# Final layer-norm tail: re-dividing the second token tile's output columns among ScalarE, GpSimd and VectorE, with the two output stores resized to match

A Trainium2 kernel in raw Bass, reviewed for correctness before it was run.

## The reference

~~~python
import math
import jax, jax.numpy as jnp
from jax import lax
import numpy as np
D_MODEL = 1024
BATCH = 1
SEQ = 256
DEPTH = 1
MOBA_HEADS = 8
MOBA_HEAD_DIM = 64
MOBA_WIDTH = MOBA_HEADS * MOBA_HEAD_DIM
MOBA_BLOCK = 256
MOBA_TOPK = 3
MOBA_QCHUNK = 16
HGRN_HEADS = 4
HGRN_EXPAND = 128
HGRN_HEAD_DIM = 128
HGRN_WIDTH = HGRN_HEADS * HGRN_EXPAND
HGRN_CHUNK = 64
IN_SIZES = (MOBA_WIDTH, MOBA_WIDTH, MOBA_WIDTH,
            HGRN_WIDTH, HGRN_WIDTH, HGRN_WIDTH, HGRN_WIDTH,
            D_MODEL, D_MODEL)
IN_COLS = sum(IN_SIZES)
PEER_HEADS = 8
PEER_NKEYS = 128
PEER_EXPERTS = PEER_NKEYS * PEER_NKEYS
PEER_KEY_DIM = 128
PEER_HALF = PEER_KEY_DIM // 2
PEER_TOPK = 16
PEER_TOKEN_CHUNK = 512
DEEPNORM_ALPHA = (2.0 * DEPTH) ** 0.25
DEEPNORM_BETA = (8.0 * DEPTH) ** -0.25
LN_EPS = 1e-5
RMS_EPS = 1e-6
kernel_name = "hybrid_moba_hgrn2_peer_deepnorm_adaln"
F32 = jnp.float32
def layer_norm(x, g, b):
    xf = x.astype(F32)
    mu = jnp.mean(xf, -1, keepdims=True)
    var = jnp.mean(jnp.square(xf - mu), -1, keepdims=True)
    y = (xf - mu) * lax.rsqrt(var + LN_EPS)
    return (y * g.astype(F32) + b.astype(F32)).astype(x.dtype)
def alibi_slopes(n_heads):
    return jnp.exp2(-8.0 * jnp.arange(1, n_heads + 1, dtype=F32) / n_heads)
def moba_attention(q, k, v):
    B, S, H, dh = q.shape
    BS = MOBA_BLOCK
    nb = -(-S // BS)
    s_pad = nb * BS
    pad = ((0, 0), (0, s_pad - S), (0, 0), (0, 0))
    q = jnp.pad(q, pad).transpose(0, 2, 1, 3) * (dh ** -0.5)
    k = jnp.pad(k, pad).transpose(0, 2, 1, 3)
    v = jnp.pad(v, pad).transpose(0, 2, 1, 3)
    kb = k.reshape(B, H, nb, BS, dh)
    vb = v.reshape(B, H, nb, BS, dh)
    kmean = jnp.mean(kb.astype(F32), axis=3)
    gate = jnp.einsum('bhsd,bhnd->bhsn', q.astype(F32), kmean)
    qblk = jnp.arange(s_pad) // BS
    past = jnp.arange(nb)[None, :] < qblk[:, None]
    gate = jnp.where(past, gate, -jnp.inf)
    topk = min(MOBA_TOPK, nb)
    gval, gidx = lax.top_k(gate, topk)
    gvalid = jnp.isfinite(gval)
    slopes = alibi_slopes(H)
    bi = jnp.arange(B)[:, None, None, None]
    hi = jnp.arange(H)[None, :, None, None]
    offs = jnp.arange(BS)
    QC = MOBA_QCHUNK
    n_q = s_pad // QC
    def chunk(ci):
        p = ci * QC
        qc = lax.dynamic_slice_in_dim(q, p, QC, axis=2)
        idx = lax.dynamic_slice_in_dim(gidx, p, QC, axis=2)
        val = lax.dynamic_slice_in_dim(gvalid, p, QC, axis=2)
        qpos = p + jnp.arange(QC)
        j = p // BS
        k_own = lax.dynamic_index_in_dim(kb, j, axis=2, keepdims=False)
        v_own = lax.dynamic_index_in_dim(vb, j, axis=2, keepdims=False)
        dist_own = (qpos[:, None] - (j * BS + offs)[None, :]).astype(F32)
        s_own = (jnp.einsum('bhqd,bhkd->bhqk', qc, k_own).astype(F32)
                 - slopes[None, :, None, None] * dist_own[None, None])
        s_own = jnp.where(dist_own[None, None] >= 0, s_own, -jnp.inf)
        k_sel = kb[bi, hi, idx]
        v_sel = vb[bi, hi, idx]
        kpos_sel = idx[..., None] * BS + offs
        dist_sel = (qpos[None, None, :, None, None] - kpos_sel).astype(F32)
        s_sel = (jnp.einsum('bhqd,bhqnkd->bhqnk', qc, k_sel).astype(F32)
                 - slopes[None, :, None, None, None] * dist_sel)
        s_sel = jnp.where(val[..., None], s_sel, -jnp.inf)
        scores = jnp.concatenate([s_own, s_sel.reshape(B, H, QC, topk * BS)], axis=-1)
        probs = jax.nn.softmax(scores, axis=-1).astype(v.dtype)
        p_own = probs[..., :BS]
        p_sel = probs[..., BS:].reshape(B, H, QC, topk, BS)
        return (jnp.einsum('bhqk,bhkd->bhqd', p_own, v_own)
                + jnp.einsum('bhqnk,bhqnkd->bhqd', p_sel, v_sel))
    out = lax.map(chunk, jnp.arange(n_q))
    out = out.transpose(1, 0, 3, 2, 4).reshape(B, s_pad, H, dh)[:, :S]
    return out.reshape(B, S, H * dh)
def hgrn2(q, f_logit, i, g, lb, norm_g):
    B, S, _ = q.shape
    H, dk, dv, C = HGRN_HEADS, HGRN_EXPAND, HGRN_HEAD_DIM, HGRN_CHUNK
    nC = S // C
    def heads(t, d):
        return t.astype(F32).reshape(B, nC, C, H, d).transpose(0, 3, 1, 2, 4)
    lbf = lb.astype(F32)
    f = lbf + (1.0 - lbf) * jax.nn.sigmoid(f_logit.astype(F32))
    qh = heads(jax.nn.silu(q.astype(F32)), dk)
    kh = heads(1.0 - f, dk)
    lfh = heads(jnp.log(f), dk)
    vh = heads(i, dv)
    b = jnp.cumsum(lfh, axis=3)
    b_last = b[:, :, :, -1:, :]
    b_ref = b[:, :, :, C // 2:C // 2 + 1, :]
    a = jnp.einsum('bhntd,bhnsd->bhnts', qh * jnp.exp(b - b_ref), kh * jnp.exp(b_ref - b))
    causal = jnp.tril(jnp.ones((C, C), dtype=bool))
    a = jnp.where(causal, a, 0.0)
    o_intra = jnp.einsum('bhnts,bhnsv->bhntv', a, vh)
    ds = jnp.einsum('bhnsd,bhnsv->nbhdv', kh * jnp.exp(b_last - b), vh)
    decay = jnp.exp(b_last[:, :, :, 0, :]).transpose(2, 0, 1, 3)
    def step(state, inp):
        d, dsc = inp
        return d[..., None] * state + dsc, state
    s0 = jnp.zeros((B, H, dk, dv), F32)
    _, s_prev = lax.scan(step, s0, (decay, ds))
    o_inter = jnp.einsum('bhntd,nbhdv->bhntv', qh * jnp.exp(b), s_prev)
    o = (o_intra + o_inter).transpose(0, 2, 3, 1, 4).reshape(B, S, H, dv)
    o = o * lax.rsqrt(jnp.mean(o * o, axis=-1, keepdims=True) + RMS_EPS)
    o = o.reshape(B, S, H * dv) * norm_g.astype(F32) * jax.nn.silu(g.astype(F32))
    return o.astype(q.dtype)
def peer(h, wq, subkeys, u_tab, v_tab):
    B, S, D = h.shape
    T = B * S
    tc = math.gcd(T, PEER_TOKEN_CHUNK)
    H, K, NK = PEER_HEADS, PEER_TOPK, PEER_NKEYS
    hf = h.reshape(T // tc, tc, D)
    def chunk(xc):
        q = (xc @ wq).astype(F32).reshape(tc, H, 2, PEER_HALF)
        s = jnp.einsum('thpd,hpnd->thpn', q, subkeys.astype(F32))
        sv, si = lax.top_k(s, K)
        cand = (sv[:, :, 0, :, None] + sv[:, :, 1, None, :]).reshape(tc, H, K * K)
        cidx = (si[:, :, 0, :, None] * NK + si[:, :, 1, None, :]).reshape(tc, H, K * K)
        best, pos = lax.top_k(cand, K)
        eidx = jnp.take_along_axis(cidx, pos, axis=-1)
        gates = jax.nn.softmax(best, axis=-1)
        u = u_tab[eidx]
        act = jax.nn.gelu(jnp.einsum('td,thkd->thk', xc, u).astype(F32), approximate=False)
        w = (gates * act).astype(xc.dtype)
        return jnp.einsum('thk,thkd->td', w, v_tab[eidx])
    return lax.map(chunk, hf).reshape(B, S, D)
def setup_inputs(seed: int = 0) -> dict:
    key = jax.random.key(seed)
    ks = jax.random.split(key, 20)
    D, L = D_MODEL, DEPTH
    n = jax.random.normal
    return {
        'x': n(ks[0], (BATCH, SEQ, D), F32),
        'c': n(ks[1], (BATCH, D), F32),
        'w_ada': n(ks[2], (L, D, 6 * D), F32) * (0.5 * D ** -0.5),
        'b_ada': n(ks[3], (L, 6 * D), F32) * 0.01,
        'w_in': n(ks[4], (L, D, IN_COLS), F32) * D ** -0.5,
        'w_branch_a': n(ks[5], (L, MOBA_WIDTH, D), F32) * (MOBA_WIDTH ** -0.5 * DEEPNORM_BETA),
        'w_branch_b': n(ks[6], (L, HGRN_WIDTH, D), F32) * (HGRN_WIDTH ** -0.5 * DEEPNORM_BETA),
        'w_out': n(ks[7], (L, D, D), F32) * (D ** -0.5 * DEEPNORM_BETA),
        'hgrn_lb': 1.0 + 0.1 * n(ks[8], (L + 1, HGRN_WIDTH), F32),
        'hgrn_norm_g': 1.0 + 0.01 * n(ks[9], (L, HGRN_WIDTH), F32),
        'ln1_g': 1.0 + 0.01 * n(ks[10], (L, D), F32),
        'ln1_b': 0.01 * n(ks[11], (L, D), F32),
        'peer_wq': n(ks[12], (L, D, PEER_HEADS * PEER_KEY_DIM), F32) * D ** -0.5,
        'peer_subkeys': n(ks[13], (L, PEER_HEADS, 2, PEER_NKEYS, PEER_HALF), F32) * PEER_HALF ** -0.5,
        'peer_u': n(ks[14], (L, PEER_EXPERTS, D), F32) * D ** -0.5,
        'peer_v': n(ks[15], (L, PEER_EXPERTS, D), F32) * DEEPNORM_BETA,
        'ln2_g': 1.0 + 0.01 * n(ks[16], (L, D), F32),
        'ln2_b': 0.01 * n(ks[17], (L, D), F32),
    }
def reference(x, c, w_ada, b_ada, w_in, w_branch_a, w_branch_b, w_out, hgrn_lb, hgrn_norm_g,
              ln1_g, ln1_b, peer_wq, peer_subkeys, peer_u, peer_v, ln2_g, ln2_b):
    B, S, D = x.shape
    lb_all = jnp.cumsum(jax.nn.softmax(hgrn_lb.astype(F32), axis=0), axis=0)
    split_at = [int(v) for v in np.cumsum(IN_SIZES)[:-1]]
    for l in range(DEPTH):
        ada = jax.nn.silu(c) @ w_ada[l] + b_ada[l]
        sh1, sc1, gt1, sh2, sc2, gt2 = jnp.split(ada[:, None, :], 6, axis=-1)
        h = x * (1.0 + sc1) + sh1
        proj = h @ w_in[l]
        qa, ka, va, hq, hf, hi, hg, ga, gb = jnp.split(proj, split_at, axis=-1)
        mh = (B, S, MOBA_HEADS, MOBA_HEAD_DIM)
        ya = moba_attention(qa.reshape(mh), ka.reshape(mh), va.reshape(mh))
        yb = hgrn2(hq, hf, hi, hg, lb_all[l], hgrn_norm_g[l])
        mixed = (jax.nn.sigmoid(ga) * (ya @ w_branch_a[l])
                 + jax.nn.sigmoid(gb) * (yb @ w_branch_b[l]))
        x = layer_norm(DEEPNORM_ALPHA * x + gt1 * (mixed @ w_out[l]), ln1_g[l], ln1_b[l])
        h2 = x * (1.0 + sc2) + sh2
        y = peer(h2, peer_wq[l], peer_subkeys[l], peer_u[l], peer_v[l])
        x = layer_norm(DEEPNORM_ALPHA * x + gt2 * y, ln2_g[l], ln2_b[l])
    return x
_drawn_inputs = setup_inputs
def setup_inputs(seed=0):
    import zlib
    import numpy as np
    out = dict(_drawn_inputs(seed))
    spreads = {}
    factors = {'b_ada': 5.304,
     'hgrn_lb': 23.841,
     'hgrn_norm_g': 200.0,
     'ln1_g': 66.909,
     'ln1_b': 66.349,
     'ln2_g': 194.414,
     'ln2_b': 188.271,
     'w_branch_a': 2.78}
    for name, (base, spread) in spreads.items():
        noise = np.random.default_rng([zlib.crc32(name.encode()), seed]).standard_normal(out[name].shape)
        drawn = base * np.exp(spread * noise) if base else spread * noise
        out[name] = __import__('jax').numpy.asarray(drawn.astype(out[name].dtype))
    for name, factor in factors.items():
        out[name] = (out[name] * factor).astype(out[name].dtype)
    return out
~~~

## The kernel before

This version passed the check below.

Parts that the change does not touch are left out, as marked.

~~~python
from contextlib import ExitStack
import concourse.bass as bass
from concourse import mybir
P = 128
F32 = mybir.dt.float32
F32R = mybir.dt.float32r
U32 = mybir.dt.uint32
I32 = mybir.dt.int32
ALU = mybir.AluOpType
ACT = mybir.ActivationFunctionType
AX = mybir.AxisListType.X
T = 256
TT = T // P
D = 1024
KC = D // P
HEADS = 8
DH = 64
HG = 4
CH = 64
NCH = T // CH
NK = 128
PH = 8
TOPK = 16
ALPHA = 2.0 ** 0.25
LN_EPS = 1e-5
RMS_EPS = 1e-6
NEG = -3.0e38
FAR = 1.0e30
HF, HQ, HI, QA, KA, VA, HGATE, GA, GB = 0, 2, 4, 6, 8, 10, 12, 14, 18
BRANCH, WOUT, WQ, NA = 22, 26, 30, 34
NATURAL = set(range(HI, HI + 2)) | set(range(HGATE, HGATE + 2)) | set(range(VA, VA + 2)) | set(range(WOUT, WQ))
DVE_EVAC = set(range(HQ, HQ + 2)) | set(range(HGATE, HGATE + 2)) | set(range(BRANCH, WQ))
NG = NK // 2
RING = 4
FIRST = 8
FW = 256 * FIRST
UP = 2 * (NA - FIRST)
VP = UP + NK
QUAD = 4
SCORES_AFTER = (0, 8, 14)
NS = 16
TD = T - NS
T1 = TD - P
QUADS = P // NS
POOL_PIECES = 22
EXP_AFTER = (8, 16, 28, 37)
NORMAL_AT = 77
INDEX_AFTER = 39
OH = T1 // 4
OH_AT = [85 + 10 * n // 7 for n in range(OH)]
GATED_AT = [OH_AT[1] - 1] + [p + 1 for p in OH_AT[1:-2:2]]
GA_U = OH_AT[0] // 2
DOT_AT = [4 + 5 * c // 2 for c in range(NS)]
GELU_AT = DOT_AT[-1] + 1
ADD_AT = [GELU_AT + 8 + 3 * c for c in range(NS)]
SPLIT_AT = 101
X1_AT = 106
ZERO = 256
ZERO_DMAS = 16
POOL_ZEROS = 7
def taken(g):
    return sum(1 for p in OH_AT if p // 2 <= g)
ADA_W, ADA_SLOTS = 1024, 4
ADA_TILES = 3 * KC
CHUNK_SLOTS = 3
X_AT = 20
GT2_ROW, GT2_LOAD, GT2_SUM, GT2_ADD = 62, 70, 72, 112
G_ROWS = 4
ADDED = 2 * (WQ - FIRST) + 1
def lo_count(m):
    return m + 1 if m < ADDED else m
def used(b, h=1):
    return 2 * (b - FIRST) + h + 1
def evac_count(b):
    mine = b in DVE_EVAC
    return sum(1 for x in range(b + 1) if (x in DVE_EVAC) == mine)
ADA_PER_BLOCK = {9: 2, 10: 1, 11: 1, 12: 1, 13: 1, 14: 2, 15: 2, 16: 2, 17: 2, 18: 2, 20: 3, 21: 1, 22: 1, 23: 1, 27: 1, 28: 1}
assert sum(ADA_PER_BLOCK.values()) == ADA_TILES
def ada_at(b):
    first = sum(n for x, n in ADA_PER_BLOCK.items() if x < b)
    return list(range(first, first + ADA_PER_BLOCK.get(b, 0)))
def layer(nc, xT_d, x_d, c_d, ada1_d, ada3_d, w_ada_d, b_cols_d, b_ada_d, w1_d, ws_d, lb_d, norm_g_d, ln1_g_d, ln1_b_d, ln1_cols_d,
          keys_d, u_d, v_d, u_rows_d, ln2_g_d, ln2_b_d, x1_d, gates_d, out_d):
    with ExitStack() as ctx:
        base = nc.sbuf_base + (-nc.sbuf_base) % 64
        def sb(name, at, shape, dt=F32):
            return nc.alloc_sbuf_tensor_at(name, [P] + list(shape), dt, offset=base + 4 * at)
        def sem(name):
            return ctx.enter_context(nc.semaphore(name))
        raw = sb("raw", 0, [RING, 1024])
        w_hi = sb("w_hi", 4096, [RING, 1024], F32R)
        w_lo = sb("w_lo", 8192, [RING, 1024], F32R)
        a_hi = sb("a_hi", 12288, [KC, T], F32R)
        a_lo = sb("a_lo", 14336, [KC, T], F32R)
        SM, AR = 16384, 17344
# ... lines 96 to 128 left out
        bn = small("bn", TT * 4 * 6)
        mv = small("mv", TT * 2)
        std = small("std", TT)
        rstd = small("rstd", TT)
        shift1 = small("shift1", 1)
        shift = small("shift", 1)
# ... lines 135 to 210 left out
        W = sb("W", AR, [NK, TD])
# ... lines 212 to 225 left out
        gt2_b = sb("gt2_b", E0 + 2048, [D])
        ln2_g = sb("ln2_g", E0 + 3072, [D])
        ln2_b = sb("ln2_b", E0 + 4096, [D])
        z2 = sb("z2", E0 + 5120, [TT, D])
        ln1_g = sb("ln1_g", E0 + 7168, [D])
        ln1_b = sb("ln1_b", E0 + 8192, [D])
# ... lines 232 to 240 left out
        def bank(name):
            return ctx.enter_context(nc.psum_tensor(name, [P, 512], F32))
        pw = [bank("pw0"), bank("pw1")]
        pv_two = ctx.enter_context(nc.psum_tensor("pv", [P, 1024], F32))
        pv = [pv_two[:, 0:512], pv_two[:, 512:1024]]
        px_two = ctx.enter_context(nc.psum_tensor("px23", [P, 1024], F32))
# ... lines 247 to 304 left out
        x1_spilled = sem("x1_spilled")
        out_done = sem("out_done")
        score_done, score_used = sem("score_done"), sem("score_used")
        best_ready, gate_exp, gate_ready = sem("best_ready"), sem("gate_exp"), sem("gate_ready")
# ... lines 309 to 320 left out
        x1_back = sem("x1_back")
        var2_ready, std2_ready, rstd_ready, shift_ready, zn_ready, z2_scaled = (sem(s) for s in (
            "var2_ready", "std2_ready", "rstd_ready", "shift_ready", "zn_ready", "z2_scaled"))
        z2_ready = sem("z2_ready")
        block = ctx.enter_context(nc.Block())
# ... lines 326 to 333 left out
        def _(sp):
# ... lines 335 to 407 left out
                                 zero[:, :].unsqueeze(1).broadcast_to([P, NK * P // ZERO // ZERO_DMAS, ZERO])) \
                        .then_inc(gt1_bias_zero_landed, 16)
                if m == VP + 1:
                    sp.wait_ge(scattered, 16 * PH * TOPK)
                    sp.wait_ge(oh_used, OH)
                    for n in range(2):
                        load_gates(n)
                k = m - UP - 2 * INDEX_AFTER - 8
                if k == 0:
                    sp.wait_ge(sp_named, 1)
                    sp.wait_ge(gate_ready, 2 * TT)
                if 0 <= k < 2 * QUADS and k % 2 == 0:
                    q = slice(k // 2 * NS, (k // 2 + 1) * NS)
                    sp.dma_start(sp_idx[q, :], sp_place[T1:P, q]).then_inc(sp_landed, 16)
                if 0 <= k < 2 * QUADS and k % 2 == 1:
                    q = slice(k // 2 * NS, (k // 2 + 1) * NS)
                    sp.dma_start(sp_gate[q, :], gate[1][T1:P, :, :].rearrange("p h k -> p (h k)")[:, q]).then_inc(sp_landed, 16)
                r = m - VP
                if r >= 2 * G_ROWS and r % G_ROWS == 0:
                    load_gates(r // G_ROWS)
                if GT2_LOAD <= r < GT2_LOAD + 4 * KC and (r - GT2_LOAD) % 4 == 0:
                    k = (r - GT2_LOAD) // 4
                    if k == 0:
                        sp.wait_ge(piece_used, VP + GT2_ROW)
                    if k >= 2:
                        sp.wait_ge(gt2_summed, k - 1)
                    sp.dma_start(ada2[k % 2][:, :], w_ada_d[k * P:(k + 1) * P, 3 * D:4 * D]).then_inc(ada2_landed[k % 2], 16)
            for half in range(2):
                q = slice(half * 512, (half + 1) * 512)
                sp.wait_ge(z2_scaled, 2 * half + 2)
                sp.dma_start(out_d[0:P, q], z2[:, 0, q]).then_inc(out_done, 16)
            sp.wait_ge(z2_ready, 1)
            sp.dma_start(out_d[P:2 * P, 512:1024], z2[:, 1, 512:1024]).then_inc(out_done, 16)
            sp.wait_ge(z2_scaled, 5)
            sp.dma_start(out_d[P:2 * P, 0:512], z2[:, 1, 0:512]).then_inc(out_done, 16)
            sp.wait_ge(out_done, 64)
        @block.gpsimd
        def _(pool):
            n = [0]
            def link(ins):
                n[0] += 1
                ins.then_inc(pool_chain, 1)
                pool.wait_ge(pool_chain, n[0])
            def split_lo(m):
                pool.wait_ge(hi_ready, m + 1)
                nc.gpsimd.tensor_tensor(w_lo[:, m % RING], raw[:, m % RING], w_hi[:, m % RING].bitcast(F32), ALU.subtract) \
                    .then_inc(lo_ready, 1)
            nc.gpsimd.memset(zero[:, :], 0.0).then_inc(zero_ready, 1)
            nc.gpsimd.memset(ones_pp[:, :], 1.0)
            nc.gpsimd.memset(ones_col[:, :], 1.0).then_inc(consts, 1)
            link(nc.gpsimd.memset(ident[:, :], 0.0))
            nc.gpsimd.affine_select(out=ident[:, :], in_=ident[:, :], compare_op=ALU.not_equal, fill=1.0,
                                    base=0, pattern=[[-1, P]], channel_multiplier=1).then_inc(consts, 1)
            link(nc.gpsimd.iota(dist[:, 0:P].bitcast(I32), pattern=[[-1, P]], base=0, channel_multiplier=1))
            link(nc.gpsimd.iota(dist[:, P:3 * P].bitcast(I32), pattern=[[-1, 2 * P]], base=P, channel_multiplier=1))
            link(nc.gpsimd.tensor_copy(dist[:, :], dist[:, :].bitcast(I32)))
            link(nc.gpsimd.affine_select(out=dist[:, 0:P], in_=dist[:, 0:P], compare_op=ALU.is_ge, fill=FAR,
                                         base=0, pattern=[[-1, P]], channel_multiplier=1))
            nc.gpsimd.affine_select(out=dist[:, P:3 * P], in_=dist[:, P:3 * P], compare_op=ALU.is_ge, fill=FAR,
                                    base=P, pattern=[[-1, 2 * P]], channel_multiplier=1).then_inc(consts, 1)
            link(nc.gpsimd.iota(token[:, :].bitcast(I32), pattern=[[0, 1]], base=0, channel_multiplier=1))
            nc.gpsimd.tensor_copy(token[:, :], token[:, :].bitcast(I32))
            link(nc.gpsimd.iota(iota[:, :].bitcast(I32), pattern=[[1, P]], base=0, channel_multiplier=0))
            nc.gpsimd.tensor_copy(iota[:, :], iota[:, :].bitcast(I32)).then_inc(consts, 1)
            pool.wait_ge(mod1_ready, KC)
            link(nc.gpsimd.memset(scan_m[:, :], 1.0))
            nc.gpsimd.memset(scan_m[:, :].rearrange("p (n c) -> p n c", c=CH)[:, :, 0:1], 0.0).then_inc(consts, 1)
            nc.gpsimd.memset(aT[:, :, :, :], 0.0).then_inc(consts, 1)
            table = gates_d.rearrange("(n i f) o -> n i (f o)", i=P, n=ZERO_DMAS)
            def clear(first, last):
# ... lines 478 to 484 left out
            pool.wait_ge(aT_copied, TT)
            nc.gpsimd.affine_select(out=aT[:, :, :, :].rearrange("p a h t -> p (a h) t"),
                                    in_=aT[:, :, :, :].rearrange("p a h t -> p (a h) t"),
                                    compare_op=ALU.is_ge, fill=0.0, base=0,
# ... lines 489 to 500 left out
            for h in range(PH):
# ... lines 502 to 505 left out
                for k in range(TOPK):
                    nc.gpsimd.indirect_dma_start(gates_d, bass.IndirectOffsetOnAxis(ap=place[:, h, k:k + 1], axis=0),
                                                 gate[0][:, h, k:k + 1], None, compute_op=ALU.add).then_inc(scattered, 16)
            def fetch(table, x):
                nc.gpsimd.indirect_dma_start(sp_row[x % 2][:, :], None, table, bass.IndirectOffsetOnAxis(
                    ap=sp_idx[:, x % NS:x % NS + 1], axis=0)).then_inc(sp_row_landed[x % 2], 16)
            pool.wait_ge(scattered, 16 * TOPK * PH)
            pool.wait_ge(sp_landed, 32 * QUADS)
            pool.wait_ge(idxT_done, 2)
            pool.wait_ge(oh_used, OH)
            for c in range(NS):
                if c >= 2:
                    pool.wait_ge(sp_summed, c - 1)
                fetch(u_rows_d, c)
            pool.wait_ge(piece_used, VP + E_ROWS)
            pool.wait_ge(x1_spilled, 16)
            pool.dma_start(x1_b[:, :, :], x1_d.rearrange("(a p) n -> p a n", p=P)).then_inc(x1_back, 16)
            pool.dma_start(ln1_g[:, :], ln1_g_d.partition_broadcast(P)).then_inc(x1_back, 16)
            pool.dma_start(ln1_b[:, :], ln1_b_d.partition_broadcast(P)).then_inc(x1_back, 16)
            pool.dma_start(gt2_b[:, :], b_ada_d[0:1, 5 * D:6 * D].rearrange("a n -> (a n)").partition_broadcast(P)) \
                .then_inc(gt2_bias_landed, 16)
            pool.dma_start(ln2_g[:, :], ln2_g_d.partition_broadcast(P)).then_inc(end_landed, 16)
            pool.dma_start(ln2_b[:, :], ln2_b_d.partition_broadcast(P)).then_inc(end_landed, 16)
            pool.wait_ge(sp_summed, NS)
            v_rows = v_d.rearrange("j i d -> (j i) d")
            for c in range(NS):
                if c >= 2:
                    pool.wait_ge(sp_added, c)
                fetch(v_rows, NS + c)
            pool.wait_ge(end_landed, 32)
            for half in range(2):
                q = slice(half * 512, (half + 1) * 512)
                pool.wait_ge(zn_ready, half + 1)
                nc.gpsimd.tensor_tensor(z2[:, 0, q], z2[:, 0, q], ln2_g[:, q], ALU.mult).then_inc(z2_scaled, 1)
                pool.wait_ge(z2_scaled, 2 * half + 1)
                nc.gpsimd.tensor_tensor(z2[:, 0, q], z2[:, 0, q], ln2_b[:, q], ALU.add).then_inc(z2_scaled, 1)
            pool.wait_ge(zn_ready, 3)
            nc.gpsimd.tensor_tensor(z2[:, 1, 0:512], z2[:, 1, 0:512], ln2_b[:, 0:512], ALU.add).then_inc(z2_scaled, 1)
        @block.scalar
        def _(act):
            def copy(out, in_, **kw):
                return nc.scalar.activation(out, in_, ACT.Copy, **kw)
            def split_hi(m):
                act.wait_ge(raw_landed[m % RING], 16 * (m // RING + 1))
                if m >= RING:
                    act.wait_ge(piece_used, m - RING + 1)
                if m == ADDED:
                    copy(w_lo[:, m % RING], raw[:, m % RING], scale=-1.0).then_inc(neg_ready, 1)
                copy(w_hi[:, m % RING], raw[:, m % RING]).then_inc(hi_ready, 1)
            def take_query(r):
                act.wait_ge(piece_used, used(WQ + r))
                copy(qpT[:, 2 * r:2 * r + 2], pw[r % 2][:, :].rearrange("p (c t) -> p c t", c=2)).then_inc(act_took, 1)
            act.dma_start(lb_raw[:, :], lb_d).then_inc(lb_landed, 16)
            act.dma_start(b_cols[:, :], b_cols_d).then_inc(small_landed, 16)
            act.wait_ge(c_landed, 16)
            nc.scalar.activation(c_sig[:, :], c_col[:, :], ACT.Sigmoid).then_inc(c_sig_ready, 1)
            act.wait_ge(lb_max_ready, 1)
            nc.scalar.activation(lb_e[:, :], lb_e[:, :], ACT.Exp).then_inc(lb_e_ready, 1)
            def split_hi1(c, h):
                q = slice(h * FW // 2, (h + 1) * FW // 2)
                if c == 0 and h:
                    act.wait_ge(raw1_head_landed, 16)
                else:
                    act.wait_ge(raw1_landed[c % CHUNK_SLOTS], 16 * (c // CHUNK_SLOTS + 1))
                if c >= 2:
                    act.wait_ge(chunk_used, c - 1)
                copy(hi1[c % 2][:, q], raw1[c % CHUNK_SLOTS][:, q]).then_inc(hi1_ready, 1)
            for half in range(2):
                act.wait_ge(sc_row_done, half + 1)
                copy(sc_row[:, half * 512:(half + 1) * 512], (pw[0], px[0])[half][:, :]).then_inc(sc_row_ready, 1)
            for c in range(KC):
# ... lines 577 to 579 left out
                for out in (a_hi, xT):
                    last = nc.scalar.activation(out[:, c], xT[:, c], ACT.Identity, scale=mod1[:, 2 * c + 1:2 * c + 2],
                                                bias=mod1[:, 2 * c:2 * c + 1])
                last.then_inc(h_hi_ready, 1)
# ... lines 584 to 589 left out
            for e in range(FIRST):
# ... lines 591 to 599 left out
                else:
                    copy(qT[:, 2 * r:2 * r + 2], src[:, :].rearrange("p (c t) -> p c t", c=2), scale=DH ** -0.5).then_inc(act_took, 1)
            for b in range(FIRST + 2, NA):
                if b != WQ + 1:
# ... lines 604 to 628 left out
                if b == FIRST + 3:
                    act.wait_ge(d_ready, 2)
                    nc.scalar.activation(k_e[:, :], q_e[:, :], ACT.Exp, scale=-1.0).then_inc(act_chain, 1)
                    act.wait_ge(act_chain, 1)
                    nc.scalar.activation(q_e[:, :], q_e[:, :], ACT.Exp)
# ... lines 634 to 704 left out
                if e == WOUT + 3:
# ... lines 706 to 708 left out
                    def h2_columns(t, ks):
                        for k in ks:
                            last = nc.scalar.activation(h2f[:, k, t * P:(t + 1) * P], x1_columns(t, k),
                                                        ACT.Identity, scale=mod2[:, KC + k:KC + k + 1], bias=mod2[:, k:k + 1])
                        return last
                    def h2_hi(t, half):
# ... lines 715 to 718 left out
                    for half in range(2):
                        q = slice(half * 512, (half + 1) * 512)
                        nc.scalar.activation(x1[:, 0, q], x1[:, 0, q], ACT.Identity, scale=rstd[:, 0:1], bias=shift1[:, :]) \
                            .then_inc(xn_ready[0], 1)
                    act.wait_ge(mod2_ln_ready, 1)
# ... lines 724 to 763 left out
            def gated(n):
# ... lines 765 to 768 left out
                for y in range(4):
                    for x, part in enumerate((g_hi[:, :].bitcast(F32), g_lo)):
                        last = copy(oh_g[:, y, x], oh[:, 1, y].bitcast(F32), scale=part[:, t + y:t + y + 1])
                last.then_inc(oh_gated, 1)
            for g in range(NG):
# ... lines 774 to 804 left out
                        h = slice(n % 2 * 4, n % 2 * 4 + 4)
                        act.wait_ge(best_ready, n + 1)
                        if n == 3:
                            copy(ident_r[:, :], ident[:, :])
                            for wide, part in ((rep_hi, a_hi), (rep_lo, a_lo)):
                                copy(wide[:, :, :, :], part[:, :, TD:T].unsqueeze(2).broadcast_to([P, KC, QUADS, NS]))
                        nc.scalar.activation(gate[n // 2][:, h], gate[n // 2][:, h], ACT.Exp).then_inc(gate_exp, 1)
            for v in range(NK - RING):
                split_hi(VP + v + RING)
                split_w(v + RING)
                if v == SPLIT_AT:
                    act.wait_ge(sp_added, NS + 1)
                    copy(sel_r[:, P - 32:P], sel[:, :])
                    copy(sp_hi[:, :], sp_acc[:, :]).then_inc(sp_added, 1)
                if v == SPLIT_AT + 3:
                    act.wait_ge(gt2_summed, KC)
                    copy(ones_r[:, :], ones_pp[:, :])
                    copy(gt2_hi[:, :], gt2_acc[:, :]).then_inc(gt2_summed, 1)
                if v == GELU_AT:
                    act.wait_ge(sp_summed, NS)
                    nc.scalar.activation(sp_w[:, :], sp_w[:, :], ACT.Gelu).then_inc(sp_summed, 1)
            nc.scalar.activation(warm[:, :], ones_col[:, :], ACT.Sqrt)
            for t in range(TT):
                act.wait_ge(var2_ready, t + 1)
                nc.scalar.activation(std[:, t:t + 1], std[:, t:t + 1], ACT.Sqrt).then_inc(std2_ready, 1)
                if t == 0:
                    act.wait_ge(shift_ready, 1)
                    for half in range(2):
                        nc.scalar.activation(z2[:, 0, half * 512:(half + 1) * 512], px[half][:, :], ACT.Identity,
                                             scale=rstd[:, 0:1], bias=shift[:, :]).then_inc(zn_ready, 1)
                else:
                    act.wait_ge(rstd_ready, 1)
                    copy(z2[:, 1, 0:512], px[2][:, :], scale=rstd[:, 1:2]).then_inc(zn_ready, 1)
        @block.tensor
        def _(pe):
            def three(out, pairs, start=True, stop=True):
                for x, (lh, ll, rh, rl) in enumerate(pairs):
                    nc.tensor.matmul(out, lh, rh, start=start and x == 0, stop=False)
                    nc.tensor.matmul(out, lh, rl, start=False, stop=False)
                    last = nc.tensor.matmul(out, ll, rh, start=False, stop=stop and x == len(pairs) - 1)
                return last
            def weights(m):
                return w_hi[:, m % RING], w_lo[:, m % RING]
            def columns_piece(m, out, act_chunk=0, chunks=KC, cols=P, halves=None, x_hi=a_hi, x_lo=a_lo):
                hi, lo = (w.rearrange("p (k c) -> p k c", k=chunks) for w in weights(m))
                if halves is not None:
                    for half in range(2):
                        pe.wait_ge(h2_lo_ready, 2 * half + 2)
                        last = three(out, [(hi[:, k], lo[:, k], a_hi[:, k], a_lo[:, k])
                                           for k in range(half * KC // 2, (half + 1) * KC // 2)], start=half == 0, stop=half == 1)
                        if half == 0:
                            keep(3, pw[1])
                    last.then_inc(piece_used, 1)
                    return
                for c in range(cols // P):
                    q = slice(c * P, (c + 1) * P)
                    last = three(out[:, c * T:(c + 1) * T],
                                 [(hi[:, k, q], lo[:, k, q], x_hi[:, act_chunk + k], x_lo[:, act_chunk + k])
                                  for k in range(chunks)])
                last.then_inc(piece_used, 1)
            def rows_piece(b, h, x_hi, x_lo, late=False):
                hi, lo = (w.rearrange("p (k c) -> p k c", k=KC // 2) for w in weights(2 * (b - FIRST) + h))
                for t in range(TT):
                    q = slice(t * P, (t + 1) * P)
                    for ks in (range(2), range(2, 4)):
# ... lines 870 to 1181 left out
        def _(dve):
# ... lines 1183 to 1191 left out
            def split_lo(m):
                dve.wait_ge(hi_ready, m + 1)
                v.tensor_tensor(w_lo[:, m % RING], raw[:, m % RING], w_hi[:, m % RING].bitcast(F32), ALU.subtract).then_inc(lo_ready, 1)
            def sum_ada(t):
                dve.wait_ge(ada_landed[t % ADA_SLOTS], 16 * (t // ADA_SLOTS + 1))
# ... lines 1197 to 1207 left out
            def split_lo1(c, h):
                q = slice(h * FW // 2, (h + 1) * FW // 2)
                dve.wait_ge(hi1_ready, 2 * c + h + 1)
                if c >= 2:
                    dve.wait_ge(chunk_used, c - 1)
                v.tensor_tensor(lo1[c % 2][:, q], raw1[c % CHUNK_SLOTS][:, q], hi1[c % 2][:, q].bitcast(F32), ALU.subtract) \
                    .then_inc(lo1_ready, 1)
            def modulation(c):
# ... lines 1216 to 1224 left out
            def h_lo(c):
                dve.wait_ge(h_hi_ready, c + 1)
                v.tensor_tensor(a_lo[:, c], xT[:, c], a_hi[:, c].bitcast(F32), ALU.subtract).then_inc(h_lo_ready, 1)
            dve.wait_ge(c_sig_ready, 1)
            mark(v.tensor_tensor(sc_col[:, :], c_col[:, :], c_sig[:, :], ALU.mult), sc_ready, 1)
            dve.wait_ge(lb_landed, 16)
            link(v.tensor_tensor(lb_max[:, :], lb_raw[:, 0:HG], lb_raw[:, HG:2 * HG], ALU.max))
            mark(v.tensor_tensor(lb_e[:, :].rearrange("p (a h) -> p a h", a=2), lb_raw[:, :].rearrange("p (a h) -> p a h", a=2),
                                 lb_max[:, :].unsqueeze(1).broadcast_to([P, 2, HG]), ALU.subtract), lb_max_ready, 1)
            dve.wait_ge(lb_e_ready, 1)
            link(v.tensor_tensor(lb_max[:, :], lb_e[:, 0:HG], lb_e[:, HG:2 * HG], ALU.add))
# ... lines 1236 to 1248 left out
            for b in range(FIRST, NA):
# ... lines 1250 to 1294 left out
                if b == FIRST + 2:
# ... lines 1296 to 1300 left out
                    v.tensor_tensor(q_e[:, :].rearrange("p (n c) -> p n c", c=CH), bc,
                                    bc[:, :, CH // 2:CH // 2 + 1].broadcast_to(full), ALU.subtract).then_inc(d_ready, 1)
                    v.tensor_tensor(k_l[:, :].rearrange("p (n c) -> p n c", c=CH),
                                    bc[:, :, CH - 1:CH].broadcast_to(full), bc, ALU.subtract).then_inc(d_ready, 1)
                if b == FIRST + 3:
                    dve.wait_ge(e_ready, 1)
# ... lines 1307 to 1346 left out
                if b == 21:
                    dve.wait_ge(act_hi, 1)
                    for t, src in enumerate((pv[1], pv[0])):
                        q = slice(t * P, (t + 1) * P)
                        last = v.tensor_tensor(y_lo[:, 4:8, q], src[:, :].rearrange("p (h t) -> p h t", h=HG),
                                               y_hi[:, 4:8, q].bitcast(F32), ALU.subtract)
                    last.then_inc(act_lo, 1)
                if b == 21:
                    dve.wait_ge(gt1_ready, 1)
                    v.tensor_tensor(acc_lo[:, :], acc[:, :], acc_hi[:, :].bitcast(F32), ALU.subtract).then_inc(gt1_ready, 1)
                if b == 22:
                    dve.wait_ge(act_hi, 2)
                    v.tensor_tensor(y_lo[:, 0:4], yaT[:, :, :], y_hi[:, 0:4].bitcast(F32), ALU.subtract).then_inc(act_lo, 1)
                if BRANCH <= e < BRANCH + 4:
                    r = e - BRANCH
# ... lines 1362 to 1371 left out
                    mark(v.tensor_tensor(m_lo[:, q].rearrange("p c t -> p (c t)"), mix[:, :],
                                         m_hi[:, q].rearrange("p c t -> p (c t)").bitcast(F32), ALU.subtract), m_lo_ready, r + 1)
                    if r == 3:
                        split_lo(2 * (b - FIRST) + 1)
# ... lines 1376 to 1404 left out
                if e == WQ - 1:
                    q = slice(3 * 256, 4 * 256)
                    def tile(t):
# ... lines 1408 to 1414 left out
                        link(v.bn_stats(bn[:, (4 * t + 3) * 6:(4 * t + 4) * 6], x1[:, t, q]))
                        link(v.bn_aggr(mv[:, 2 * t:2 * t + 2], bn[:, 24 * t:24 * t + 24]))
                        v.tensor_scalar(std[:, t:t + 1], mv[:, 2 * t + 1:2 * t + 2], LN_EPS, None, ALU.add).then_inc(var_ready, 1)
                    def inverse(t):
                        dve.wait_ge(std_ready, t + 1)
                        link(v.reciprocal(rstd[:, t:t + 1], std[:, t:t + 1]))
                    def h2_lo(t, half):
                        k = slice(half * 4, half * 4 + 4)
                        dve.wait_ge(h2_hi_ready, 2 * half + t + 1)
                        v.tensor_tensor(a_lo[:, k, t * P:(t + 1) * P], h2f[:, k, t * P:(t + 1) * P],
                                        a_hi[:, k, t * P:(t + 1) * P].bitcast(F32), ALU.subtract).then_inc(h2_lo_ready, 1)
                    tile(0)
                    inverse(0)
                    v.scalar_tensor_tensor(shift1[:, :], mv[:, 0:1], -1.0, rstd[:, 0:1], ALU.mult, ALU.mult).then_inc(shift1_ready, 1)
                    tile(1)
                    inverse(1)
                    def normalise(n):
                        v.tensor_scalar(x1[:, 1, n], x1[:, 1, n], mv[:, 2:3], rstd[:, 1:2], ALU.subtract, ALU.mult) \
                            .then_inc(xn_ready[1], 1)
                    def columns(ks):
# ... lines 1435 to 1524 left out
            def gates(t, n):
                h = slice(4 * n, 4 * n + 4)
                need(at["last"])
                v.tensor_tensor(gate[t][:, h], best[t][:, h], best[t][:, h, 0:1].broadcast_to([P, 4, TOPK]), ALU.subtract) \
                    .then_inc(best_ready, 1)
                if t == 0:
# ... lines 1531 to 1542 left out
            def one_hots(n):
                t = T1 - 4 * n - 4
                if n == 0:
                    dve.wait_ge(idx_ready, 2)
                    v.tensor_tensor(g_lo[:, :], idx[:, 2], g_hi[:, :].bitcast(F32), ALU.subtract)
                if n == 1:
                    dve.wait_ge(idxT_done, 2)
# ... lines 1550 to 1622 left out
            def split_w(r):
                dve.wait_ge(wsplit_hi, r + 1)
                if r >= RING:
                    dve.wait_ge(piece_used, VP + r - RING + 1)
                v.tensor_tensor(ws_lo[:, r % RING, 0:TD], W[:, r], ws_hi[:, r % RING, 0:TD].bitcast(F32), ALU.subtract).then_inc(wsplit_lo, 1)
            for p in range(m - UP - 3, 2 * NG):
                if p == 2 * NG - 1:
# ... lines 1630 to 1654 left out
            for r in range(RING, NK):
# ... lines 1656 to 1690 left out
                if r == SPLIT_AT + 4:
                    dve.wait_ge(sp_added, NS + 2)
                    v.memset(sel_r[:, 0:P - 32].bitcast(F32), 0.0)
                    v.tensor_tensor(sp_lo[:, :], sp_acc[:, :], sp_hi[:, :].bitcast(F32), ALU.subtract).then_inc(sp_added, 1)
                if r == GT2_ADD - 2:
                    dve.wait_ge(gt2_summed, KC + 1)
                    v.tensor_tensor(gt2_lo[:, :], gt2_acc[:, :], gt2_hi[:, :].bitcast(F32), ALU.subtract).then_inc(gt2_summed, 1)
                if r == GT2_ADD + 4:
                    dve.wait_ge(gt2_done, 1)
                    dve.wait_ge(gt2_bias_landed, 16)
                    for half in range(2):
                        q = slice(half * 512, (half + 1) * 512)
                        ins = v.tensor_tensor(gt2_b[:, q], pw[half][:, :], gt2_b[:, q], ALU.add)
                    ins.then_inc(gt2_added, 1)
                    dve.wait_ge(gt2_added, 1)
                if X1_AT <= r < X1_AT + 4:
                    t = (r - X1_AT) % TT
                    dve.wait_ge(x1_back, 48)
                    if r < X1_AT + TT:
                        link(v.tensor_tensor(x1_b[:, t], x1_b[:, t], ln1_g[:, :], ALU.mult))
                    else:
                        link(v.tensor_tensor(x1_b[:, t], x1_b[:, t], ln1_b[:, :], ALU.add))
            dve.wait_ge(end_landed, 32)
            def residual(t, half):
                y, q = px[2 * t + half], slice(half * 512, (half + 1) * 512)
                dve.wait_ge(y_done, 2 * t + half + 1)
                link(v.tensor_tensor(y[:, :], y[:, :], gt2_b[:, q], ALU.mult))
                link(v.scalar_tensor_tensor(y[:, :], x1_b[:, t, q], ALPHA, y[:, :], ALU.mult, ALU.add))
                i = (2 * t + half) * 6
                return v.bn_stats(bn[:, i:i + 6], y[:, :])
            def variance(t):
                link(v.bn_aggr(mv[:, 2 * t:2 * t + 2], bn[:, 12 * t:12 * t + 12]))
                v.tensor_scalar(std[:, t:t + 1], mv[:, 2 * t + 1:2 * t + 2], LN_EPS, None, ALU.add).then_inc(var2_ready, 1)
            residual(0, 0)
            link(residual(0, 1))
            variance(0)
            dve.wait_ge(std2_ready, 1)
            link(v.reciprocal(rstd[:, 0:1], std[:, 0:1]))
            v.scalar_tensor_tensor(shift[:, :], mv[:, 0:1], -1.0, rstd[:, 0:1], ALU.mult, ALU.mult).then_inc(shift_ready, 1)
            residual(1, 0)
            link(residual(1, 1))
            variance(1)
            v.scalar_tensor_tensor(px[2][:, :], px[2][:, :], mv[:, 2:3], ln2_g[:, 0:512], ALU.subtract, ALU.mult)
            dve.wait_ge(std2_ready, 2)
            v.reciprocal(rstd[:, 1:2], std[:, 1:2]).then_inc(rstd_ready, 1)
            dve.wait_ge(rstd_ready, 1)
            link(v.scalar_tensor_tensor(px[3][:, :], px[3][:, :], mv[:, 2:3], ln2_g[:, 512:1024], ALU.subtract, ALU.mult))
            v.scalar_tensor_tensor(z2[:, 1, 512:1024], px[3][:, :], rstd[:, 1:2], ln2_b[:, 512:1024], ALU.mult, ALU.add) \
                .then_inc(z2_ready, 1)
def kernel(**inputs):
    import numpy as np
    import concourse.bacc as bacc
    from concourse.bass_utils import run_bass_kernel_spmd
    a = {k: np.asarray(x) for k, x in inputs.items()}
    def columns(w):
        n = w.shape[1] // 256
        return w.reshape(KC, P, n, 2, P).transpose(2, 1, 3, 0, 4).reshape(n, P, 2048)
    def rows(w):
        n = w.shape[1] // 256
        return w.reshape(KC, P, n, 256).transpose(2, 1, 0, 3).reshape(n, P, 2048)
    w_in = a["w_in"][0]
    cuts = np.cumsum([512] * 7 + [1024])
    qa, ka, va, hq, hf, hi, hg, ga, gb = np.split(w_in, cuts, axis=1)
    br = [a[k][0].reshape(HG, P, 4, 256).transpose(2, 1, 0, 3).reshape(4, P, 1, 1024) for k in ("w_branch_a", "w_branch_b")]
    w1 = np.concatenate([hf, hq, hi, qa], axis=1).reshape(KC, P, FW)
    ada1, ada3 = (a["w_ada"][0][:, q:q + 2 * D].reshape(D, 2, KC, P).transpose(2, 3, 1, 0) for q in (0, 3 * D))
    ws = np.concatenate([columns(ka), rows(va), rows(hg),
                         columns(ga), columns(gb), np.concatenate(br, axis=2).reshape(4, P, 2048),
                         rows(a["w_out"][0]), columns(a["peer_wq"][0])])
    u = a["peer_u"][0].reshape(P, NG, 2, KC, P).transpose(1, 4, 2, 3, 0).reshape(NG, P, 2048)
    v = a["peer_v"][0].reshape(P, NK, D).transpose(1, 0, 2)
    u_rows = a["peer_u"][0].reshape(P, NK, D).transpose(1, 0, 2).reshape(NK * P, D)
    arrays = {
        "xT": a["x"][0].T, "x": a["x"][0], "c": a["c"][0].reshape(KC, P).T, "ada1": ada1, "ada3": ada3, "w_ada": a["w_ada"][0][:, 2 * D:],
        "b_cols": a["b_ada"][0, 0:2 * D].reshape(2, KC, P).transpose(2, 1, 0).reshape(P, 2 * KC), "b_ada": a["b_ada"],
        "w1": w1, "ws": ws, "lb": a["hgrn_lb"].reshape(2, HG, P).transpose(2, 0, 1).reshape(P, 2 * HG),
        "norm_g": a["hgrn_norm_g"][0], "ln1_g": a["ln1_g"][0], "ln1_b": a["ln1_b"][0],
        "ln1_cols": np.concatenate([y.reshape(KC, P).T for y in (a["ln1_b"][0], a["ln1_g"][0], a["b_ada"][0, 3 * D:4 * D],
                                                                 a["b_ada"][0, 4 * D:5 * D])], axis=1),
        "keys": a["peer_subkeys"][0].transpose(1, 3, 0, 2).reshape(P, PH, NK),
        "u": u, "v": v, "u_rows": u_rows, "ln2_g": a["ln2_g"][0], "ln2_b": a["ln2_b"][0],
    }
    arrays = {"in_" + k: np.ascontiguousarray(x) for k, x in arrays.items()}
    nc = bacc.Bacc("TRN2", target_bir_lowering=False, num_devices=1)
    args = [nc.dram_tensor(k, x.shape, mybir.dt.from_np(x.dtype), kind="ExternalInput").ap() for k, x in arrays.items()]
    args.append(nc.dram_tensor("x1_spill", (T, D), F32).ap())
    args.append(nc.dram_tensor("gates_spill", (NK * P * P, 1), F32).ap())
    args.append(nc.dram_tensor("out_0", (T, D), F32, kind="ExternalOutput").ap())
# ... lines 1779 to 1782 left out
~~~

## The change

The last rows of the output finish through two paths: ScalarE and GpSimd handle the first 512 columns of token tile 1, and VectorE handles the other 512. The change shortens the ScalarE and GpSimd share to the first `Z_CUT = 352` columns. VectorE scales and biases columns 352 to 511 with one extra fused instruction, and the two output DMAs are cut at the same column. The aim is to balance the two paths so that the last store starts earlier.

~~~diff
--- before.py
+++ after.py
@@ -57,8 +57,9 @@
 X1_AT = 106
 ZERO = 256
 ZERO_DMAS = 16
 POOL_ZEROS = 7
+Z_CUT = 352
 def taken(g):
     return sum(1 for p in OH_AT if p // 2 <= g)
 ADA_W, ADA_SLOTS = 1024, 4
 ADA_TILES = 3 * KC
@@ -436,11 +437,11 @@
                 q = slice(half * 512, (half + 1) * 512)
                 sp.wait_ge(z2_scaled, 2 * half + 2)
                 sp.dma_start(out_d[0:P, q], z2[:, 0, q]).then_inc(out_done, 16)
             sp.wait_ge(z2_ready, 1)
-            sp.dma_start(out_d[P:2 * P, 512:1024], z2[:, 1, 512:1024]).then_inc(out_done, 16)
+            sp.dma_start(out_d[P:2 * P, Z_CUT:1024], z2[:, 1, Z_CUT:1024]).then_inc(out_done, 16)
             sp.wait_ge(z2_scaled, 5)
-            sp.dma_start(out_d[P:2 * P, 0:512], z2[:, 1, 0:512]).then_inc(out_done, 16)
+            sp.dma_start(out_d[P:2 * P, 0:Z_CUT], z2[:, 1, 0:Z_CUT]).then_inc(out_done, 16)
             sp.wait_ge(out_done, 64)
         @block.gpsimd
         def _(pool):
             n = [0]
@@ -539,9 +540,9 @@
                 nc.gpsimd.tensor_tensor(z2[:, 0, q], z2[:, 0, q], ln2_g[:, q], ALU.mult).then_inc(z2_scaled, 1)
                 pool.wait_ge(z2_scaled, 2 * half + 1)
                 nc.gpsimd.tensor_tensor(z2[:, 0, q], z2[:, 0, q], ln2_b[:, q], ALU.add).then_inc(z2_scaled, 1)
             pool.wait_ge(zn_ready, 3)
-            nc.gpsimd.tensor_tensor(z2[:, 1, 0:512], z2[:, 1, 0:512], ln2_b[:, 0:512], ALU.add).then_inc(z2_scaled, 1)
+            nc.gpsimd.tensor_tensor(z2[:, 1, 0:Z_CUT], z2[:, 1, 0:Z_CUT], ln2_b[:, 0:Z_CUT], ALU.add).then_inc(z2_scaled, 1)
         @block.scalar
         def _(act):
             def copy(out, in_, **kw):
                 return nc.scalar.activation(out, in_, ACT.Copy, **kw)
@@ -833,9 +834,9 @@
                         nc.scalar.activation(z2[:, 0, half * 512:(half + 1) * 512], px[half][:, :], ACT.Identity,
                                              scale=rstd[:, 0:1], bias=shift[:, :]).then_inc(zn_ready, 1)
                 else:
                     act.wait_ge(rstd_ready, 1)
-                    copy(z2[:, 1, 0:512], px[2][:, :], scale=rstd[:, 1:2]).then_inc(zn_ready, 1)
+                    copy(z2[:, 1, 0:Z_CUT], px[2][:, 0:Z_CUT], scale=rstd[:, 1:2]).then_inc(zn_ready, 1)
         @block.tensor
         def _(pe):
             def three(out, pairs, start=True, stop=True):
                 for x, (lh, ll, rh, rl) in enumerate(pairs):
@@ -1729,12 +1730,13 @@
             v.scalar_tensor_tensor(shift[:, :], mv[:, 0:1], -1.0, rstd[:, 0:1], ALU.mult, ALU.mult).then_inc(shift_ready, 1)
             residual(1, 0)
             link(residual(1, 1))
             variance(1)
-            v.scalar_tensor_tensor(px[2][:, :], px[2][:, :], mv[:, 2:3], ln2_g[:, 0:512], ALU.subtract, ALU.mult)
+            link(v.scalar_tensor_tensor(px[2][:, :], px[2][:, :], mv[:, 2:3], ln2_g[:, 0:512], ALU.subtract, ALU.mult))
             dve.wait_ge(std2_ready, 2)
             v.reciprocal(rstd[:, 1:2], std[:, 1:2]).then_inc(rstd_ready, 1)
             dve.wait_ge(rstd_ready, 1)
+            v.scalar_tensor_tensor(z2[:, 1, Z_CUT:512], px[2][:, Z_CUT:512], rstd[:, 1:2], ln2_b[:, Z_CUT:512], ALU.mult, ALU.add)
             link(v.scalar_tensor_tensor(px[3][:, :], px[3][:, :], mv[:, 2:3], ln2_g[:, 512:1024], ALU.subtract, ALU.mult))
             v.scalar_tensor_tensor(z2[:, 1, 512:1024], px[3][:, :], rstd[:, 1:2], ln2_b[:, 512:1024], ALU.mult, ALU.add) \
                 .then_inc(z2_ready, 1)
 def kernel(**inputs):
~~~

## The check

The check is the build for the chip, then a run in the instruction-level simulator with its race detector on. The run must end, and the outputs must be finite and agree with the reference within bounds. The ways it can end:

A. it passes
B. a data race: two accesses to the same memory (SBUF, PSUM or DRAM) that nothing orders, a PSUM bank conflict among them
C. a semaphore race: a wait that different increments can meet, or an increment or clear that is not ordered with a wait and can change what the wait sees
D. deadlock or hang: instructions wait on each other for ever, whether the build finds the cycle, the simulator stops, or the run times out
E. NaN or inf turns up in an output or on the way
F. wrong values: finite, but they differ from the reference by more than the check allows
G. a read of memory that was never written or still holds another tile's data, or an access out of bounds
H. the build refuses the kernel: no space, an operand or instruction that the hardware rules do not allow, or a check of the builder such as low-precision accumulation
I. the chip stops the program with an error

## The review, before the run

**Column coverage.** ScalarE writes `z2[:, 1, 0:352]` and GpSimd adds `ln2_b[:, 0:352]` in place. VectorE writes 352:512 and 512:1024. The stores take 352:1024 and 0:352. Every column is stored once, and VectorE's columns do not overlap those of ScalarE and GpSimd in SBUF.

**Semaphore counts.**
- `zn_ready` gets two increments at t=0 and one at t=1, and GpSimd waits for 3.
- `z2_scaled` gets four increments from tile 0 and one from tile 1, and SP waits for 5.
- `out_done` gets four stores of 16, and SP waits for 64.
- `rstd_ready` rises once, and both its waiters ask for 1.
- The extra VectorE `link` adds one increment and one wait to that engine's own chain. No cycle appears.

**Store of 352:1024.** It waits only for `z2_ready`, which the final VectorE instruction raises. The new write to `z2[:, 1, Z_CUT:512]` precedes the linked px[3] instruction on the same engine, so it is complete by then. No ScalarE or GpSimd column is in this store.

**px[2] write before its reads.** The centring `scalar_tensor_tensor` is now linked. The reciprocal then raises `rstd_ready`, and both readers wait for that. Reads after the write are ordered on both engines.

**Operands.** The new instruction has the form already used on px[3]: one PSUM tensor, one SBUF tensor, a `[P,1]` SBUF scalar and an SBUF output, all starting at partition 0. `ln2_b` is covered by `end_landed` 32, and two engines reading it in SBUF is harmless. The slices stay in bounds and aligned.

**Earlier users of the z2 bytes.** VectorE has passed every `y_done` and `std2_ready` 2 before the new write. In the kernel before, it wrote the neighbouring columns after these same waits.

**Numerics.** Columns 352 to 511 get `px*rstd + ln2_b` in one instruction instead of two. The formula is unchanged.

**Least trusted place: bank px[2] after `rstd_ready`.** px[2] is 512 fp32 columns, which is 2 KiB and one whole PSUM bank. Two engines are released by the same increment:
- ScalarE runs `act.wait_ge(rstd_ready, 1)` and then `copy(z2[:, 1, 0:Z_CUT], px[2][:, 0:Z_CUT], ...)`.
- VectorE runs `dve.wait_ge(rstd_ready, 1)` and then the new read of `px[2][:, Z_CUT:512]`.

Nothing orders these two reads. ScalarE's 352 columns need roughly 290 ns at one element per cycle, plus fixed cost. VectorE's 160 columns need about 170 ns plus fixed cost. They start together, so they overlap almost certainly.

Both cover all 128 partitions, so they share the bank in all four quadrants. Disjoint columns do not help. The Trainium skill's PSUM page says two engines may not access one bank and quadrant at the same time, and it counts ScalarE-read against VectorE-read as a collision even on disjoint columns.

The old tail avoided this. After `rstd_ready`, ScalarE had px[2] to itself while VectorE worked only on px[3]. Tile 0 is also split by bank: ScalarE reads px[0] and px[1] while VectorE works on px[2] and px[3]. The added `link` orders the earlier write, not the two reads.

A safe form would hold VectorE's slice until ScalarE's copy had raised `zn_ready` to 3. Alternatively, the cut could fall on a bank boundary.

The remaining doubt is whether the detector reports a bank conflict between two reads, or only when one side writes. A byte-level detector would see two harmless reads and the kernel would pass, since everything else closes.

Chances: A 39, B 55, C 1, D 1, E 0.5, F 1, G 1, H 1, I 0.5.

Forecast: B

## The result

The version failed with a data race.

~~~text
PsumBankConflict: PSUM bank conflict (core 0): Activation READ(px23) and the earlier DVE READ(px23) both use PSUM bank 4, partitions 0-31, and nothing orders them: the earlier instruction is DVE instruction #1358 and engine Activation is only synchronized with DVE instructions through #1357. Two engines may not access one 2048-byte PSUM bank within the same 32-partition quadrant at the same time, reads included and whether or not their bytes overlap (here partitions 0-127 on DVE and 0-127 on Activation): the bank is one single-ported RAM per partition and the hardware does not arbitrate. On trn2 the NEFF runs to completion and NRT reports TRAINIUM_NC_ERROR_TYPE_PSUM_COLLISION (NRT_EXEC_COMPLETED_WITH_ERR, code 1004), a colliding read can return corrupted data and a colliding Activation or DVE write is mostly dropped; measured for every pairing of a PE write, an Activation read or write and a DVE read or write in one block, clean across quadrants and across banks. Order the two with a semaphore wait, or put them on different banks. (neuron-cc's scheduler fences such pairs, in a pass concourse does not run; Tile serializes the accesses to each PSUM bank.)
Prior Instruction I-13690 : DVE TensorScalarPtr wait:S[rstd_ready]>=1 out=[dt.float32@z2_187_set+1376:[[2048, 128], [1, 160]]] in=[dt.float32@px23_set+352:[[1024, 128], [1, 160]], dt.float32@rstd_84_set+1:[[2, 128], [1, 1]], dt.float32@ln2_b_186_set+352:[[1024, 128], [1, 160]]] op0=AluOpType.mult reverse0=False op1=AluOpType.add reverse1=False apply_transpose=False is_tensor_scalar_addr=False is_scalar_tensor_tensor=True is_tensor_tensor_scan=False negate_second_output=False 
Current Instruction I-3631 : ACT Activation wait:S[rstd_ready]>=1 out=[dt.float32@z2_187_set+1024:[[2048, 128], [1, 352]]] in=[dt.float32@px23_set:[[1024, 128], [1, 352]], 0, dt.float32@rstd_84_set+1:[[2, 128], [1, 1]], 0] func=ActivationFunctionType.Copy  update:S[zn_ready]++1
~~~

## The repair

A later version passed the same check. Against the failing version:

~~~diff
--- before.py
+++ after.py
@@ -1729,20 +1729,21 @@
             link(v.reciprocal(rstd[:, 0:1], std[:, 0:1]))
             v.scalar_tensor_tensor(shift[:, :], mv[:, 0:1], -1.0, rstd[:, 0:1], ALU.mult, ALU.mult).then_inc(shift_ready, 1)
             residual(1, 0)
             link(residual(1, 1))
             variance(1)
             link(v.scalar_tensor_tensor(px[2][:, :], px[2][:, :], mv[:, 2:3], ln2_g[:, 0:512], ALU.subtract, ALU.mult))
             dve.wait_ge(std2_ready, 2)
             v.reciprocal(rstd[:, 1:2], std[:, 1:2]).then_inc(rstd_ready, 1)
             dve.wait_ge(rstd_ready, 1)
-            v.scalar_tensor_tensor(z2[:, 1, Z_CUT:512], px[2][:, Z_CUT:512], rstd[:, 1:2], ln2_b[:, Z_CUT:512], ALU.mult, ALU.add)
             link(v.scalar_tensor_tensor(px[3][:, :], px[3][:, :], mv[:, 2:3], ln2_g[:, 512:1024], ALU.subtract, ALU.mult))
+            dve.wait_ge(zn_ready, 3)
+            link(v.scalar_tensor_tensor(z2[:, 1, Z_CUT:512], px[2][:, Z_CUT:512], rstd[:, 1:2], ln2_b[:, Z_CUT:512], ALU.mult, ALU.add))
             v.scalar_tensor_tensor(z2[:, 1, 512:1024], px[3][:, :], rstd[:, 1:2], ln2_b[:, 512:1024], ALU.mult, ALU.add) \
                 .then_inc(z2_ready, 1)
 def kernel(**inputs):
     import numpy as np
     import concourse.bacc as bacc
     from concourse.bass_utils import run_bass_kernel_spmd
     a = {k: np.asarray(x) for k, x in inputs.items()}
     def columns(w):
         n = w.shape[1] // 256
~~~

## Why

**The fault.** Two lines read the same PSUM bank after the same semaphore increment. On ScalarE, `act.wait_ge(rstd_ready, 1)` is followed by `copy(z2[:, 1, 0:Z_CUT], px[2][:, 0:Z_CUT], scale=rstd[:, 1:2])`. On VectorE, `dve.wait_ge(rstd_ready, 1)` is followed by the added `v.scalar_tensor_tensor(z2[:, 1, Z_CUT:512], px[2][:, Z_CUT:512], ...)`.

`px[2]` is the first half of the tensor named `px23`: 512 fp32 columns, which is 2048 bytes per partition and one whole bank. The tool calls it bank 4. Columns 0 to 351 and 352 to 511 do not share a byte, but they share that bank on all 128 partitions. The checker's rule is per bank and 32-partition quadrant, with reads included.

**How the message comes about.** Both instructions in the report carry `wait:S[rstd_ready]>=1`. In VectorE's code order, the reciprocal raises `rstd_ready` and the new slice follows it. By that order, #1357 is the reciprocal and #1358 is the slice. The semaphore orders ScalarE behind VectorE only "through #1357", so nothing places the slice before or after ScalarE's copy. The tool names #1358 as the earlier instruction and ScalarE's read as the current one.

Before the change, VectorE went from the reciprocal straight to `px[3]`, which is the other bank of `px23`. ScalarE was the only reader of `px[2]` after `rstd_ready`.

**The repair.** The line that cures it is `dve.wait_ge(zn_ready, 3)`, placed before the slice.
- `zn_ready` receives two increments from ScalarE's tile 0 halves. The third comes from the tile 1 copy itself, attached to that instruction.
- A value of 3 therefore means ScalarE has finished reading `px[2]`.
- This is a real ordering of the two accesses, not a silenced check.

The wait closes no cycle. ScalarE's tile 1 copy waits for `rstd_ready`, and ScalarE waits for `var2_ready` and `shift_ready` on the way to it; VectorE raises all three before it reaches the new wait. GpSimd also waits for `zn_ready` 3, and a second waiter changes no count.

**What is not the cure.**
- Moving the slice behind the `px[3]` centring step does not order the two engines. It gives VectorE work on the other bank while ScalarE copies. Its effect on time is not shown.
- The `link` put around the moved slice orders VectorE with itself, before the final write that raises `z2_ready`. VectorE's `link` is defined in lines left out, so the evidence does not settle whether the check needs it there.
- The `link` added to the `px[2]` centring step is in both the failing and the passing version.
- `Z_CUT = 352`, the resized stores and GpSimd's shorter add are unchanged by the repair, so none of them fails the check by itself. The cut inside a bank is what made two engines read that bank.

Wait, move and `link` came in one version. The wait alone, with the slice left in its old place, should also order the pair; that is not run.

## On a chip

Very likely: the Trainium skill's PSUM page reports, measured on trn2, that a ScalarE read overlapping a VectorE read on one bank and quadrant raises `PSUM_COLLISION`, ends with status 1004 and mostly returns wrong data, even on disjoint columns. Both reads are released by the same increment, so an overlap is likely, though this kernel was not run on a chip. The wrong values would land in tile 1's first 512 output columns.

## The review in hindsight

The review forecast B and named the exact pair. The deciding step was to ask which accesses one `rstd_ready` increment releases, and then to compare them by bank instead of by column: "Both cover all 128 partitions, so they share the bank in all four quadrants. Disjoint columns do not help." It also separated the added `link`, which "orders the earlier write, not the two reads", and its first proposed remedy, waiting for `zn_ready` to reach 3, is the one the repair uses.

Two points were weaker. It left 39 for a pass on the doubt whether the detector reports two reads. The rule it cited counts reads against reads on the chip, and item B of the check names a PSUM bank conflict, though neither states what the detector covers. Its other remedy, a cut on a bank boundary, would put the cut back at column 512 and so undo the change.

## What to carry to other kernels

When work on a PSUM tile is re-divided between ScalarE and VectorE, compare the two accesses by 2 KiB bank and 32-partition quadrant, not by column. Two reads of disjoint columns in one bank and quadrant still need an order. A semaphore that releases both engines orders each behind the producer but not against each other. To order them, make one engine wait for an increment attached to the other's access, and give it work on another bank meanwhile.
